# A change to a kernel

A Trainium2 kernel in raw Bass. Each change is traced through the code before it is run; then its result is given, and at the end why.

## The inputs

From the reference program:

~~~python
D_MODEL = 1024
BATCH = 1
SEQ = 256
DEPTH = 1
DEC_BATCH = 8
DEC_SEQ = 1
PAST_LEN = 2048
PAGE_SIZE = 128
D_CONV = D_MODEL
CONV_W = 3
D_SSM = D_MODEL
SSM_H = 16
SSM_GROUPS = D_SSM // SSM_H
STATE_N = 64
DT_MIN = 0.001
DT_MAX = 0.1
N_EXPERTS = 64
TOP_K = 8
N_ROUTE_GROUPS = 8
TOPK_GROUPS = 4
D_EXPERT = 256
D_SHARED = 256
ROUTED_SCALE = 2.5
LN_EPS = 1e-5
ALPHA = (2.0 * DEPTH) ** 0.25
BETA = (8.0 * DEPTH) ** -0.25
D_IN = 3 * D_CONV + D_SSM + 2 * D_MODEL
kernel_name = "hybrid_shortconv_s5_moe_decode_step"
F32 = jnp.float32
~~~

The reference program's inputs, by name, type and shape:

~~~text
x_prompt: float32 [1, 256, 1024]
x_sample: float32 [8, 1, 1024]
state_conv: float32 [1, 8, 2, 1024]
state_ssm_re: float32 [1, 8, 64, 64]
state_ssm_im: float32 [1, 8, 64, 64]
w_in: float32 [1, 1024, 6144]
b_in: float32 [1, 6144]
conv_w: float32 [1, 3, 1024]
w_conv_out: float32 [1, 1024, 1024]
a_re: float32 [1, 64, 64]
a_im: float32 [1, 64, 64]
log_dt: float32 [1, 64]
ssm_b_re: float32 [1, 64, 64, 16]
ssm_b_im: float32 [1, 64, 64, 16]
ssm_c_re: float32 [1, 64, 16, 64]
ssm_c_im: float32 [1, 64, 16, 64]
ssm_d: float32 [1, 1024]
w_glu: float32 [1, 1024, 1024]
b_glu: float32 [1, 1024]
w_ssm_out: float32 [1, 1024, 1024]
w_o: float32 [1, 1024, 1024]
ln1_g: float32 [1, 1024]
ln1_b: float32 [1, 1024]
w_router: float32 [1, 1024, 64]
router_bias: float32 [1, 64]
w_gate: float32 [1, 64, 1024, 256]
w_up: float32 [1, 64, 1024, 256]
w_down: float32 [1, 64, 256, 1024]
ws_gate: float32 [1, 1024, 256]
ws_up: float32 [1, 1024, 256]
ws_down: float32 [1, 256, 1024]
ln2_g: float32 [1, 1024]
ln2_b: float32 [1, 1024]
~~~

## The kernel

This version passes the check below. Parts that the changes do not touch are left out, as marked.

~~~python
from contextlib import ExitStack
import numpy as np
import concourse.bass as bass
from concourse import mybir
ALU = mybir.AluOpType
ACT = mybir.ActivationFunctionType
AX = mybir.AxisListType
F32 = mybir.dt.float32
I32 = mybir.dt.int32
BF16 = mybir.dt.bfloat16
P = 128
D = 1024
KC = D // P
LP = 256
NS = 8
T = LP + NS
G, H, N = 64, 16, 64
NT = G * N // P
PB = P // 32
SEG = 64
NSEG = LP // SEG
SS = NS // NSEG
ROW = SEG + SS
HC = KC // 2
E = 64
F = 256
FC = F // P
TOPK, RG, TOPG = 8, 8, 4
EG = E // RG
ROUTED_SCALE = 2.5
EPS = 1e-5
ALPHA = 2.0 ** 0.25
TC = 3
US, CG, XC, BG, GA, GB, CONV, GLU, SSM, OUT = (i * KC for i in range(10))
STRIPS = 10 * KC
RING = 4
UNIT = 2
UNITS = NT // UNIT
TURN_AT = 6
X_FROM = CG + 4
Y_AFTER = [35, 36, 38, 39, 41, 42, 44, 45]
X_PARTS = 4
V_BIN = 0
V_BGLU = V_BIN + 6 * KC
V_CW = V_BGLU + KC
V_D = V_CW + 3 * KC
V_LN = V_D + KC
V_ARE = V_LN + 4 * KC
V_AIM = V_ARE + NT
V_LDT = V_AIM + NT
V_RB = V_LDT + NT
NV = V_RB + E
EXP_C = [1.0 / 5040, 1.0 / 720, 1.0 / 120, 1.0 / 24, 1.0 / 6, 0.5, 1.0, 1.0]
LN2_HI, LN2_LO = 0.693359375, -2.12194440e-4
PI2_A, PI2_B, PI2_C = 6.28125, 1.9350051879882812e-03, 3.0199159819567e-07
MAGIC = 12582912.0
GONE = -1e30
class Steps:
    def __init__(self, eng, sem):
        self.eng, self.sem, self.n = eng, sem, 0
    def did(self, ins):
        ins.then_inc(self.sem, 1)
        self.n += 1
        return self.n
    def settle(self):
        self.eng.wait_ge(self.sem, self.n)
def build(nc, x_t, w_front, vecs, b_sm, c_sm, h0, conv_state, w_router, w_gu, w_dn,
          o_y, o_conv_p, o_conv_s, o_ssm_p, o_ssm_s):
    with ExitStack() as ctx:
        def sb(name, shape, dt=F32):
            return ctx.enter_context(nc.sbuf_tensor(name, shape, dt))
        def sem(name):
            return ctx.enter_context(nc.semaphore(name))
        def carve(flat, *shapes):
            at, out = 0, []
            for shape in shapes:
                n = int(np.prod(shape))
                names = "abcd"[:len(shape)]
                v = flat[:, at:at + n].rearrange(f"p ({' '.join(names)}) -> p {' '.join(names)}", **{m: k for m, k in zip(names, shape)})
                out.append(v)
                at += n
            assert at <= flat.shape[1], (at, flat.shape)
            return out
        SL = 64
        SLOTS = 4
        PAIRS = E // 2
        BIG = float(1 << 20)
        GU_BANK = 0
        SUM_BANKS = (1, 7, 4, 5)
        SUMS = len(SUM_BANKS)
        MEAN_BANK, SQUARE_BANK = (4, 2), (7, 6)
        SHARED_BANKS = (7, 4, 5, 1)
        LAST_BANKS = (3, 6, 1, 7, 0, 5, 4, 3)
        vec = sb("vec", [P, NV])
        ident = sb("ident", [P, P])
        ones = sb("ones", [P, P])
        tri = sb("tri", [P, P])
        tri16 = sb("tri16", [P, P], BF16)
        ones16 = sb("ones16", [P, P], BF16)
        mu = sb("mu", [P, 3, T])
        sml = sb("sml", [P, 24, NT])
# ... lines 102 to 104 left out
        xT = sb("xT", [P, KC, T])
        us = sb("us", [P, KC, T])
        cgb = sb("cgb", [P, KC, T])
        xcb = sb("xcb", [P, KC, T])
        bgb = sb("bgb", [P, KC, T])
        ring = sb("ring", [P, RING, KC, P])
# ... lines 111 to 127 left out
        top8, cmp, before, scores_t = carve(x_rows, (TC, RG, 8), (TC, RG, RG), (RG, RG), (2 * P,))
# ... lines 129 to 132 left out
        SLOT_PAIRS = ((4, 5), (0, 1), (2, 3))
        DOWN_PAIRS = ((4, 5), (0, 1), (2, 3), (7, 5), (0, 1), (2, 3))
# ... lines 135 to 139 left out
        S, = carve(s_flat.bitcast(BF16), (2, TC, 2 * SL))
        sw, = carve(sw_flat.bitcast(BF16), (2, T))
        pk, = carve(pk_flat.bitcast(BF16), (TC, E))
        wr_g = y_flat[:, D:D + KC * E].rearrange("p (k e) -> p k e", k=KC)
        HT = T - P
        logits_t = y_flat[:, D + KC * E:D + KC * E + HT]
        sw_last, channel_sum, sw_sums = carve(xT[:].rearrange("p k t -> p (k t)"), (T,), (T,), (2, T))
        meta, dest, gain, row_sum = carve(sml[:].rearrange("p a t -> p (a t)"), (2, 2), (2, 1), (2, 1), (2, 1))
        r_, x1, sq = xcb[:], cgb[:], us[:]
        acc = x1
        tok = [P, P, NS]
        x_dram = nc.dram_tensor("x_rows_dram", [T, D], F32, kind="Internal").ap()
        tokid = small[:, 0:TC]
        router_bias = sml[:, 23, 0:1]
        psum = ctx.enter_context(nc.psum_tensor("banks", [P, 8, 512], F32))
        Y_BANK = (4, 5)
        X_BANKS = (psum[:, 0:2], psum[:, 2:4], psum[:, 4:6])
        scores_in = psum[:].rearrange("p b f -> p (b f)")[:, 6 * 512 - E:6 * 512 - E + TC * E].rearrange("p (c e) -> p c e", c=TC)
        s_vec, s_b, s_c, s_h0, s_cst = (sem(n) for n in ("vec_loaded", "b_loaded", "c_loaded", "h0_loaded", "cst_loaded"))
        slot_loaded = [sem(f"slot{i}_loaded") for i in range(RING)]
        x_in = [sem(f"x_part{i}_loaded") for i in range(X_PARTS)]
        second_strip = [sem(f"second_strip_half{h}_loaded") for h in range(2)]
        strips_done = sem("strips_done")
        bank_free = [sem(f"bank{i}_free") for i in range(2)]
# ... lines 164 to 192 left out
        m_ready = sem("m_ready")
        conv_stored = sem("conv_stored")
        ssm_stored = sem("ssm_stored")
        centered = sem("centered")
        squared = sem("squared")
        stat_out = sem("stat_out")
        var_ready = sem("var_ready")
        std_ready = sem("std_ready")
        x1_ready = sem("x1_ready")
        logits_ready = sem("logits_ready")
        scores_ready = sem("scores_ready")
        gained = sem("router_gained")
        bias_out = sem("router_bias_out")
# ... lines 206 to 210 left out
        router_loaded = sem("router_loaded")
# ... lines 212 to 260 left out
        def over_segments(table, k):
            return table[:, UNIT * k:UNIT * k + UNIT].rearrange("p (o t) s -> p o t s", o=1).broadcast_to([P, NSEG, UNIT, SEG])
        def by_segments(ap):
            return ap.rearrange("p t (g s) -> p g t s", s=SEG)
        def half_prod(k, i):
            return (prod, prod_odd)[k // 2 % 2][:, k % 2, i].rearrange("p (g t s) -> p g t s", t=UNIT, s=SEG)
        def with_sine(c, u, r):
            return prod[:, c % 2, 2 * u + r].rearrange("p (g t s) -> p g t s", t=UNIT, s=SEG)
        def prompt_part(r, k):
            return xt[:, r, :, UNIT * k:UNIT * k + UNIT, 0:SEG]
        def samples(ap):
            return ap.rearrange("p t (g i) -> p g t i", i=SS)
        with nc.Block() as block:
            PER_TURN = 6
            TURNS = (PAIRS - 2) // PER_TURN
            MORE = (6, 5, 5, 6)
            MOST = TURNS + sum(MORE)
            assert 2 + PER_TURN * TURNS == PAIRS and len(MORE) == T // SL
            def n_turns(eng):
                eng.wait_ge(lists_ready, 1)
                return eng.value_load(rounds[0:1, 0:1], min_val=TURNS, max_val=MOST)
            HALVES = [slice(D // 2 * h, D // 2 * (h + 1)) for h in range(2)]
            @block.sync
            def _(sp):
                for i in range(X_PARTS):
                    part = slice(KC // X_PARTS * i, KC // X_PARTS * (i + 1))
                    sp.dma_start(xT[:, part], x_t[:, part]).then_inc(x_in[i], 16)
                    sp.dma_start(ring[:, 0, part], w_front[0, :, P * part.start:P * part.stop]).then_inc(x_in[i], 16)
                    if i == 0:
                        sp.dma_start(vec[:], vecs).then_inc(s_vec, 16)
                for h in range(2):
                    sp.dma_start(ring[:, 1, HC * h:HC * h + HC], w_front[1, :, P * HC * h:P * HC * (h + 1)]).then_inc(second_strip[h], 16)
                sp.dma_start(ring[:, 2], w_front[2]).then_inc(slot_loaded[2], 16)
                sp.dma_start(b_in_sm, b_sm).then_inc(s_b, 16)
                sp.dma_start(ring[:, 3], w_front[3]).then_inc(slot_loaded[3], 16)
                sp.dma_start(h0s, h0).then_inc(s_h0, 16)
                sp.dma_start(cst[:], conv_state).then_inc(s_cst, 16)
                sp.dma_start(cS, c_sm).then_inc(s_c, 16)
                def load_gu(s, w, halves=range(2)):
                    for h in halves:
                        sp.dma_start(gu[s][:, HC * h:HC * h + HC], w[:, HC * 2 * F * h:HC * 2 * F * (h + 1)]).then_inc(gu_in[s][h], 16)
                parts = [("gu", 2, 0), ("dn", 2, 0), ("gu", 3, 1), ("dn", 3, 1), ("gu", 0, 4), ("dn", 4, 2), ("gu", 4, 2), ("dn", 5, 3), ("gu", E, 3), ("dn", E, 6)]
                for n in range(RING, STRIPS):
                    sp.wait_ge(strips_done, n - RING + 1)
                    sp.dma_start(ring[:, n % RING], w_front[n]).then_inc(slot_loaded[n % RING], 16)
                    if n == CONV + RING:
                        sp.wait_ge(u_ready, 1)
                        sp.dma_start(o_conv_p, cgb[:, :, LP - 2:LP]).then_inc(conv_stored, 16)
                        sp.dma_start(o_conv_s[:, :, 0], cst[:, :, 1]).then_inc(conv_stored, 16)
                        sp.dma_start(o_conv_s[:, :, 1], cgb[:, :, LP:T]).then_inc(conv_stored, 16)
                    if n == GLU + 2:
                        sp.wait_ge(fin_ready, 4)
                        sp.dma_start(o_ssm_p, sml[:, 18:20]).then_inc(ssm_stored, 16)
                        sp.dma_start(o_ssm_s, h0s).then_inc(ssm_stored, 16)
                        sp.wait_ge(y_ready_ssm, KC)
                        sp.dma_start(wr, w_router).then_inc(router_loaded, 16)
                    if n > GLU + 2 and n % 2 == 0 and parts:
                        kind, e, s = parts.pop(0)
                        if s == 4:
                            sp.wait_ge(ssm_stored, 16 * 2)
                        if kind == "gu":
                            load_gu(s, w_gu[e])
                        else:
                            sp.dma_start(dn[s], w_dn[e]).then_inc(dn_in[s], 16)
                sp.wait_ge(strips_done, STRIPS)
                load_gu(5, w_gu[1])
                sp.dma_start(dn[4], w_dn[0]).then_inc(dn_in[4], 16)
                sp.wait_ge(stat_out, 2)
                sp.dma_start(dn[5], w_dn[1]).then_inc(dn_in[5], 16)
                sp.wait_ge(x1_scaled, KC)
                sp.dma_start(dn[7], w_dn[6]).then_inc(dn_in[7], 16)
                for c in range(TC):
# ... lines 333 to 339 left out
                def refill(it, slots, downs, experts):
                    for h, through in enumerate((gu_mid, gu_done)):
                        sp.wait_ge(through, it + 1)
                        for s, e in zip(slots, experts):
                            sp.dma_start(gu[s][:, HC * h:HC * h + HC], w_gu[bass.ds(e, 1), :, HC * 2 * F * h:HC * 2 * F * (h + 1)].rearrange("o p f -> (o p) f")).then_inc(gu_in[s][h], 16)
                    sp.wait_ge(dn_done, it + 1)
                    for s, e in zip(downs, experts):
                        if s is not None:
                            sp.dma_start(dn[s], w_dn[bass.ds(e, 1)].rearrange("o p f -> (o p) f")).then_inc(dn_in[s], 16)
# ... lines 349 to 362 left out
            def _(pool):
                st = Steps(pool, pool_own)
                st.did(pool.memset(ones[:], 1.0))
                st.did(pool.memset(ones16[:], 1.0))
                st.settle()
                pool.affine_select(out=ident[:], in_=ones[:], pattern=[[-1, P]], compare_op=ALU.is_equal,
                                   fill=0.0, base=0, channel_multiplier=1).then_inc(ident_ready, 1)
                pool.affine_select(out=tri[:], in_=ones[:], pattern=[[1, P]], compare_op=ALU.is_gt,
                                   fill=0.0, base=0, channel_multiplier=-1).then_inc(before_ready, 1)
                pool.wait_ge(s_c, 16)
                pool.tensor_scalar(cS[:, 1], cS[:, 1], -1.0, None, ALU.mult).then_inc(negc_ready, 1)
                for k in range(UNITS):
                    pool.wait_ge(demod_done, k + 1)
                    pool.tensor_tensor(prompt_part(0, k), half_prod(k, 0), half_prod(k, 1), ALU.add)
                    pool.tensor_tensor(prompt_part(1, k), half_prod(k, 2), half_prod(k, 3), ALU.subtract).then_inc(xt_made, 1)
                pool.wait_ge(bx_ready, 2 * UNITS)
                pool.tensor_scalar(c_re_neg, cS[:, 0], -1.0, None, ALU.mult).then_inc(negc_ready, 1)
                pool.wait_ge(scanned, 1)
                for r in range(2):
                    pool.tensor_copy(samples(h0s[:, r]), xt[:, r, :, :, SEG:ROW]).then_inc(fin_ready, 1)
                pool.wait_ge(router_loaded, 16)
                pool.wait_ge(y_ready_ssm, KC)
                for k in range(KC):
                    pool.tensor_scalar(wr_g[:, k], wr[:, k], vec[:, V_LN + k:V_LN + k + 1], None, ALU.mult).then_inc(gained, 1)
                pool.wait_ge(strips_done, STRIPS)
                pool.affine_select(out=before, in_=ones[:, 0:RG * RG].rearrange("p (g h) -> p g h", g=RG), pattern=[[1, RG], [-1, RG]],
                                   compare_op=ALU.is_gt, fill=0.0, base=0, channel_multiplier=0).then_inc(before_ready, 1)
                for b in range(2):
                    pool.wait_ge(bank_free[b], STRIPS // 2)
                for u in range(2):
                    pool.iota(iota[:, u].rearrange("p (a c b) -> p a c b", a=2, c=8), pattern=[[32, 2], [1 - 2 * u, 8], [8, 4]], base=7 * u,
                              channel_multiplier=0, allow_small_or_imprecise_dtypes=True).then_inc(iotas_ready, 1)
                pool.iota(tokid, pattern=[[P, TC]], base=1, channel_multiplier=1, allow_small_or_imprecise_dtypes=True).then_inc(iotas_ready, 1)
                pool.iota(token_no, pattern=[[1, T]], base=1, channel_multiplier=0, allow_small_or_imprecise_dtypes=True).then_inc(numbers_ready, 1)
                pool.wait_ge(rows_stored, 16 * TC)
                pool.wait_ge(gathers_cleared, 1)
                last_x = pool.to_reg(T - 1)
                def gather(u):
                    pool.sem_inc(rows_moved, 1)
                    pool.indirect_dma_start(x_rows, None, x_dram, bass.IndirectOffsetOnAxis(ap=idx[:, u:u + 1], axis=0),
                                            bounds_check=last_x, oob_is_err=False).then_inc(gathered[u], 16)
                for u in range(2):
                    pool.wait_ge(idx_ready, u + 1)
                    if u:
                        pool.wait_ge(turned, 1)
                    gather(u)
                turns = n_turns(pool)
                def gather_next(it, u):
                    pool.wait_ge(idx_ready, it + 3)
                    pool.wait_ge(turned, it + 2)
                    gather(u)
                with pool.Fori(0, turns) as q:
                    for k in range(PER_TURN):
                        gather_next(q * PER_TURN + k, k % 2)
            @block.scalar
            def _(act):
                act.wait_ge(before_ready, 1)
                act.activation(tri16[:], tri[:], ACT.Copy).then_inc(tri_ready, 1)
                act.wait_ge(angles_ready, 1)
                act.activation(sml[:, 8:10], sml[:, 8:10], ACT.Sin).then_inc(sines_ready, 1)
                act.wait_ge(s_vec, 16)
                def projected(n, out, func):
                    act.wait_ge(strips_done, n + 1)
                    act.activation(out[:, n % KC], psum[:, 6 + n % 2, 0:T], func,
                                   bias=vec[:, V_BIN + n:V_BIN + n + 1]).then_inc(bank_free[n % 2], 1)
                for n in range(US, TURN_AT):
                    projected(n, us, ACT.Identity)
# ... lines 430 to 446 left out
                act.activation(us[:], us[:], ACT.Gelu_apprx_tanh).then_inc(z_ready, 1)
                for n in range(GLU, SSM):
                    act.wait_ge(strips_done, n + 1)
                    act.activation(xcb[:, n % KC], psum[:, 6 + n % 2, 0:T], ACT.Sigmoid,
                                   bias=vec[:, V_BGLU + n % KC:V_BGLU + n % KC + 1]).then_inc(bank_free[n % 2], 1)
                def squares(nth, src):
                    for n in range(KC):
                        act.wait_ge(centered, nth * KC + n + 1)
                        act.activation(sq[:, n], src[:, n], ACT.Square).then_inc(squared, 1)
                    act.wait_ge(var_ready, nth + 1)
                    act.activation(mu[:, 1], mu[:, 0], ACT.Abs_reciprocal_sqrt).then_inc(std_ready, 1)
                squares(0, r_)
                act.activation(sml[0:1, 22, 0:1], ones[0:1, 0:1], ACT.Sigmoid)
                act.wait_ge(bias_out, 1)
                act.activation(router_bias, psum[:, 1, 0:1], ACT.Copy).then_inc(bias_ready, 1)
                act.wait_ge(scores_cleared, 1)
                act.wait_ge(bias_ready, 1)
                act.wait_ge(logits_scaled, 2)
                act.activation(scores_t[:, 0:HT], logits_t, ACT.Sigmoid, bias=router_bias).then_inc(scores_ready, 1)
                for n in range(KC):
                    act.wait_ge(x1_scaled, n + 1)
                    act.activation(x1[:, n], x1[:, n], ACT.Identity, bias=vec[:, V_LN + KC + n:V_LN + KC + n + 1]).then_inc(x1_ready, 1)
                for c in range(TC):
                    act.wait_ge(xrow_turned, c + 1)
                    act.activation(xrow[c][0:tok[c]], psum[0:tok[c], 2 * (c % 2):2 * (c % 2) + 2].rearrange("p b f -> p (b f)"), ACT.Copy).then_inc(xrow_ready, 1)
                act.wait_ge(picks_ready, 1)
                act.activation(x_rows.rearrange("p (k m) -> p k m", m=P), ones[:].rearrange("p (o m) -> p o m", o=1).broadcast_to([P, KC, P]),
                               ACT.Copy, scale=0.0).then_inc(gathers_cleared, 1)
                turns = n_turns(act)
                def rows_in(it):
                    act.wait_ge(turned, it)
                    act.activation(xg.rearrange("p (b k) s -> p b (k s)", b=2), psum[:, 2:4], ACT.Copy).then_inc(xg_ready, 1)
# ... lines 479 to 484 left out
                for n in range(KC):
                    act.activation(acc[:, n], x1[:, n], ACT.Copy, scale=ALPHA).then_inc(acc_ready, 1)
                def visit(it, u, first=False, last=False):
                    act.wait_ge(gu_done, it + 1)
                    if first:
# ... lines 490 to 497 left out
                    if last:
                        act.wait_ge(gain_ready, it + 1)
                        for h, half in enumerate(HALVES):
                            act.wait_ge(last_dn, h + 1)
                            act.activation(y_rest[:, half], psum[:, 4 + h, :], ACT.Copy, scale=gain[:, u]).then_inc(last_rows, 1)
                        return
                    act.wait_ge(dn_done, it + 1)
                    act.wait_ge(gain_ready, it + 1)
                    act.activation(y_terms[:, 0], psum[:, 4:6].rearrange("p b f -> p (b f)"), ACT.Copy, scale=gain[:, u]).then_inc(first_term, 1)
                    act.wait_ge(rest_ready, it + 1)
                    act.activation(y_terms[:, 1], y_rest, ACT.Copy).then_inc(second_term, 1)
# ... lines 509 to 514 left out
                for n in range(KC):
                    act.wait_ge(y_scaled, n + 1)
                    act.activation(x1[:, n], x1[:, n], ACT.Identity, bias=vec[:, V_LN + 3 * KC + n:V_LN + 3 * KC + n + 1]).then_inc(y_ready, 1)
            @block.vector
            def _(dve):
                st = Steps(dve, dve_own)
                def do(ins):
                    st.did(ins)
                    st.settle()
                V = vec
                a_re, a_im, ldt = (V[:, c:c + NT] for c in (V_ARE, V_AIM, V_LDT))
                S_ = [sml[:, i] for i in range(24)]
                dt_, ard, aid, mag, lr, li, fr, fi = S_[0:8]
                sin_, cos_, t0, t1, t2, t3 = S_[8:14]
                def exp(out, x):
                    do(dve.tensor_scalar(t0, x, 1.4426950408889634, MAGIC, ALU.mult, ALU.add))
                    do(dve.tensor_scalar(t0, t0, -MAGIC, None, ALU.add))
                    do(dve.tensor_scalar(t0, t0, -126.0, 127.0, ALU.max, ALU.min))
                    do(dve.scalar_tensor_tensor(t1, t0, -LN2_HI, x, ALU.mult, ALU.add))
                    do(dve.scalar_tensor_tensor(t1, t0, -LN2_LO, t1, ALU.mult, ALU.add))
                    do(dve.tensor_scalar(t2, t1, EXP_C[0], None, ALU.mult))
                    for c in EXP_C[1:-1]:
                        do(dve.scalar_tensor_tensor(t2, t2, c, t1, ALU.add, ALU.mult))
                    do(dve.tensor_scalar(t3.bitcast(I32), t0, 127.0, 8388608.0, ALU.add, ALU.mult))
                    do(dve.scalar_tensor_tensor(out, t2, EXP_C[-1], t3, ALU.add, ALU.mult))
# ... lines 540 to 570 left out
                def wide(v, m):
                    return v.rearrange("p (t o) -> p t o", o=1).broadcast_to([P, NT, m])
# ... lines 573 to 666 left out
                def turned_forward(k):
                    ct, sn = over_segments(cosT, k), over_segments(sinT, k)
                    g_re, g_im = prompt_part(0, k), prompt_part(1, k)
                    c = UNIT * k // PB
                    u = k % (PB // UNIT)
                    st.did(dve.tensor_tensor(with_sine(c, u, 0), g_im, sn, ALU.mult))
                    do(dve.tensor_tensor(with_sine(c, u, 1), g_re, sn, ALU.mult))
                    dve.tensor_tensor(g_re, g_re, ct, ALU.mult)
                    dve.tensor_tensor(g_im, g_im, ct, ALU.mult).then_inc(rot_done, 1)
                def skip_added(c):
                    dve.wait_ge(y_ready_ssm, c + 1)
                    y = psum[:, Y_BANK[c % 2], 0:T].rearrange("p (g s) -> p g s", s=ROW)
                    u_p = us[:, c, 0:LP].rearrange("p (g s) -> p g s", s=SEG)
                    u_s = us[:, c, LP:T].rearrange("p (g i) -> p g i", i=SS)
                    skip = V[:, V_D + c:V_D + c + 1]
                    dve.scalar_tensor_tensor(u_p, u_p, skip, y[:, :, 0:SEG], ALU.mult, ALU.add)
                    dve.scalar_tensor_tensor(u_s, u_s, skip, y[:, :, SEG:ROW], ALU.mult, ALU.add).then_inc(y_used, 1)
                def convolution():
                    for b in range(2):
                        dve.wait_ge(bank_free[b], BG // 2)
                    dve.wait_ge(s_cst, 16)
                    do(dve.tensor_tensor(cgb[:], cgb[:], xcb[:], ALU.mult))
                    dve.sem_inc(u_ready, 1)
                    def cw(k, n):
                        return V[:, V_CW + k * KC + n:V_CW + k * KC + n + 1]
# ... lines 692 to 702 left out
                    for b in range(2):
                        dve.wait_ge(bank_free[b], GA // 2)
                    do(dve.tensor_tensor(xcb[:], xcb[:], bgb[:], ALU.mult))
                    dve.sem_inc(v_ready, 1)
# ... lines 707 to 713 left out
                    skip_added(c_)
                for b in range(2):
                    dve.wait_ge(bank_free[b], CONV // 2)
                for n in range(CONV, GLU):
                    dve.wait_ge(strips_done, n + 1)
                    dve.tensor_tensor(bgb[:, n % KC], psum[:, 6 + n % 2, 0:T], gab[:, n % KC], ALU.mult).then_inc(bank_free[n % 2], 1)
                dve.wait_ge(z_ready, 1)
                dve.wait_ge(conv_stored, 16 * 3)
                for n in range(GLU, SSM):
                    dve.wait_ge(bank_free[n % 2], n // 2 + 1)
                    dve.tensor_tensor(cgb[:, n % KC], us[:, n % KC], xcb[:, n % KC], ALU.mult).then_inc(glu_ready, 1)
                for n in range(SSM, OUT):
                    c_ = n % KC
                    dve.wait_ge(strips_done, n + 1)
                    dve.tensor_tensor(gbb[:, c_], psum[:, 6 + n % 2, 0:T], gbb[:, c_], ALU.mult).then_inc(bank_free[n % 2], 1)
                    dve.wait_ge(bank_free[n % 2], n // 2 + 1)
                    dve.tensor_tensor(bgb[:, c_], gbb[:, c_], bgb[:, c_], ALU.add).then_inc(m_ready, 1)
                for n in range(OUT, STRIPS):
                    dve.wait_ge(strips_done, n + 1)
                    dve.scalar_tensor_tensor(xcb[:, n % KC], xT[:, n % KC], ALPHA, psum[:, 6 + n % 2, 0:T], ALU.mult, ALU.add).then_inc(bank_free[n % 2], 1)
                for b in range(2):
                    dve.wait_ge(bank_free[b], STRIPS // 2)
                def center(nth, src, n):
                    dve.wait_ge(stat_out, 2 * nth + 1)
                    dve.scalar_tensor_tensor(src[:, n], psum[:, MEAN_BANK[nth], 0:T], -1.0 / D, src[:, n], ALU.mult, ALU.add).then_inc(centered, 1)
                def deviation(nth):
                    dve.wait_ge(centered, KC * (nth + 1))
                    dve.wait_ge(stat_out, 2 * nth + 2)
                    do(dve.tensor_scalar(mu[:, 0], psum[:, SQUARE_BANK[nth], 0:T], 1.0 / D, EPS, ALU.mult, ALU.add))
                    dve.sem_inc(var_ready, 1)
                    dve.wait_ge(std_ready, nth + 1)
                    do(dve.scalar_tensor_tensor(mu[:, 2], mu[:, 1], -0.5, mu[:, 0], ALU.mult, ALU.mult))
                    do(dve.tensor_tensor(mu[:, 2], mu[:, 2], mu[:, 1], ALU.mult))
                    do(dve.scalar_tensor_tensor(mu[:, 0], mu[:, 2], 1.5, mu[:, 1], ALU.add, ALU.mult))
                biased, masked, left, picked = (rt[:, i] for i in range(4))
                gs, rank, cnt = (group[:, i] for i in range(3))
                total, cm, over = small[:, 30:33], small[:, 33:34], small[:, 34:38]
                def constants():
                    dve.memset(scores_t, 0.5).then_inc(scores_cleared, 1)
                    dve.wait_ge(iotas_ready, 3)
                    st.did(dve.memset(pk, 0.0))
                    st.did(dve.tensor_copy(val[:, :, :, 1, 0], tokid[:, 0:1].rearrange("p (c o) -> p c o", o=1).broadcast_to([P, TC, E])))
                    st.did(dve.memset(val[:, :, :, 1, 2], 0.0))
                    for c in range(TC):
                        st.did(dve.memset(val[:, c, :, 1, 1], float(P * c)))
                for n in range(KC):
                    center(0, r_, n)
                constants()
                deviation(0)
                dve.wait_ge(logits_ready, 1)
                for half, tokens in enumerate((slice(0, HT), slice(P, T))):
                    rows = slice(E * half, E * half + E)
                    dve.tensor_tensor(logits_t[rows], psum[rows, 0, 0:HT], mu[rows, 0, tokens], ALU.mult).then_inc(logits_scaled, 1)
                for n in range(KC):
                    dve.scalar_tensor_tensor(x1[:, n], r_[:, n], vec[:, V_LN + n:V_LN + n + 1], mu[:, 0], ALU.mult, ALU.mult).then_inc(x1_scaled, 1)
                dve.wait_ge(scores_turned, 1)
                rb = vec[:, V_RB:V_RB + E].rearrange("p (o e) -> p o e", o=1).broadcast_to([P, TC, E])
# ... lines 771 to 805 left out
                do(dve.tensor_reduce(cm, psum[:, 6, TC * E:TC * E + E], AX.X, ALU.max))
                def select(u, pair, nth):
                    p2 = pos[:, :, bass.ds(pair * 2, 2)]
                    dve.tensor_tensor(S[:, u].rearrange("p c (j s) -> p c j s", j=2),
                                      iota[:, u].rearrange("p (c j s) -> p c j s", c=1, j=1).broadcast_to([P, TC, 2, SL]),
                                      p2.rearrange("p c (j s) -> p c j s", s=1).broadcast_to([P, TC, 2, SL]), ALU.is_equal).then_inc(select_ready, 1)
                    dve.wait_ge(select_ready, nth)
                    dve.tensor_scalar(p2, p2, -float(SL), None, ALU.add).then_inc(shifted, 1)
                def number(u, base):
                    dve.wait_ge(dve_idx, base + 2)
                    dve.tensor_scalar(dest[:, u], meta[:, u, 1:2], 0.0, BIG, ALU.is_equal, ALU.mult).then_inc(dve_idx, 1)
                    dve.wait_ge(dve_idx, base + 3)
                    dve.scalar_tensor_tensor(idx[:, u:u + 1], meta[:, u, 1:2], -1.0, dest[:, u], ALU.add, ALU.add).then_inc(idx_ready, 1)
                def indices(u, base):
                    for j in range(2):
                        h = slice(SL * j, SL * j + SL)
                        dve.tensor_reduce(meta[h, u], psum[h, 6, 6 * j:6 * j + 6].rearrange("p (q v) -> p q v", q=2), AX.X, ALU.add).then_inc(dve_idx, 1)
                    number(u, base)
                for u in range(2):
# ... lines 825 to 859 left out
                def add(n, first, bank):
                    dve.wait_ge(combined, first + (n + 1))
                    dve.tensor_tensor(acc[:, n], acc[:, n], psum[:, bank, 0:T], ALU.add).then_inc(added, 1)
                def visit(it, u, before=None, last=False):
                    dve.wait_ge(idx_ready, it + 1)
                    dve.tensor_scalar(sw_last if last else sw[:, u], token_no, meta[:, u, 1:2], None, ALU.is_equal).then_inc(sw_ready, 1)
                    dve.tensor_copy(gain[:, u], meta[:, u, 0:1]).then_inc(gain_ready, 1)
                    if not last:
# ... lines 868 to 903 left out
                dve.wait_ge(shared_added, 1)
                dve.tensor_reduce(channel_sum, acc.rearrange("p k t -> p t k"), AX.X, ALU.add).then_inc(channels_summed, 1)
                for h, half in enumerate(HALVES):
                    dve.wait_ge(last_rows, h + 1)
# ... lines 908 to 916 left out
                for n in range(KC):
                    dve.scalar_tensor_tensor(x1[:, n], acc[:, n], vec[:, V_LN + 2 * KC + n:V_LN + 2 * KC + n + 1], mu[:, 0], ALU.mult, ALU.mult).then_inc(y_scaled, 1)
            @block.tensor
            def _(pe):
                def strip(n, rhs, rhs_ready=None, between=None):
                    if n >= 2:
                        pe.wait_ge(slot_loaded[n % RING], 16 * (n // RING + (0 if n % RING < 2 else 1)))
                        pe.wait_ge(bank_free[n % 2], n // 2)
                    for k in range(KC):
                        if rhs_ready is not None:
                            pe.wait_ge(rhs_ready, k + 1)
                        if n == 0 and k % (KC // X_PARTS) == 0:
                            pe.wait_ge(x_in[k // (KC // X_PARTS)], 16 * 2)
                        if n == 1 and k % HC == 0:
                            pe.wait_ge(second_strip[k // HC], 16)
                        ins = pe.matmul(psum[:, 6 + n % 2, 0:T], ring[:, n % RING, k], rhs[:, k], start=(k == 0), stop=(k == KC - 1))
                        if k == KC - 1:
                            ins.then_inc(strips_done, 1)
                        if between is not None:
                            between(k)
                def state_inputs(c, r):
                    nth = 4 * c + 2 * r
                    if r == 0:
                        pe.wait_ge(bank_free[c % 2], c // 2 + 1)
                    if nth > 1:
                        pe.wait_ge(bx_used, nth - 1)
                    for i in range(PB):
                        rows = slice(32 * i, 32 * i + 32)
                        ins = pe.matmul(X_BANKS[(nth + i // UNIT) % 3][:, i % UNIT, 0:T], bT[rows, r, c, :], us[rows, c, :], start=True, stop=True)
                        if i % UNIT == UNIT - 1:
                            ins.then_inc(bx_ready, 1)
# ... lines 948 to 961 left out
                def keep_warm(n, bank):
                    for _ in range(n):
                        pe.matmul(psum[:, bank, 0:P], ident[:], ident[:], start=True, stop=True)
# ... lines 965 to 976 left out
                    def inputs_between(k, n=n):
                        if k % HC == HC - 1:
                            state_inputs(n - X_FROM, k // HC)
# ... lines 980 to 990 left out
                for n in range(GLU, SSM):
                    strip(n, us)
                for n in range(SSM, OUT):
                    strip(n, cgb, rhs_ready=glu_ready if n == SSM else None)
                def column_sum(k, src, bank):
                    return pe.matmul(psum[:, bank, 0:T], ones[:], src[:, k], start=(k == 0), stop=(k == KC - 1))
                def sum_residual(k):
                    pe.wait_ge(bank_free[(OUT + k) % 2], (OUT + k) // 2 + 1)
                    return column_sum(k, r_, MEAN_BANK[0])
                for n in range(OUT, STRIPS):
                    strip(n, bgb, rhs_ready=m_ready if n == OUT else None)
                    if n > OUT:
                        sum_residual(n - 1 - OUT)
                sum_residual(KC - 1).then_inc(stat_out, 1)
                def sum_squares(nth):
                    for k in range(KC):
                        pe.wait_ge(squared, nth * KC + k + 1)
                        ins = column_sum(k, sq, SQUARE_BANK[nth])
                    ins.then_inc(stat_out, 1)
                pe.wait_ge(router_loaded, 16)
                for k in range(KC):
                    for half in range(2):
                        ins = pe.matmul(psum[E * half:E * half + E, 1, 0:1], wr[:, k], vec[:, V_LN + KC + k:V_LN + KC + k + 1], start=(k == 0), stop=(k == KC - 1))
                ins.then_inc(bias_out, 1)
                sum_squares(0)
                pe.wait_ge(gained, KC)
                for k in range(KC):
                    for half, tokens in enumerate((slice(0, HT), slice(P, T))):
                        ins = pe.matmul(psum[E * half:E * half + E, 0, 0:HT], wr_g[:, k], r_[:, k, tokens], start=(k == 0), stop=(k == KC - 1))
                ins.then_inc(logits_ready, 1)
                def turn_scores():
                    pe.wait_ge(scores_ready, 1)
                    for c, (half, at) in enumerate(((0, 0), (1, 0), (1, P))):
                        rows = slice(E * half, E * half + E)
                        ins = pe.transpose(scores_in[:, c], scores_t[rows, at:at + P], ident[rows, rows])
                    ins.then_inc(scores_turned, 1)
                def shared_in(f, first, end):
                    for k in range(first, end):
                        ins = pe.matmul(psum[:, SHARED_BANKS[f], 0:T], gu[3][:, k, f * P:f * P + P], x1[:, k], start=(k == 0), stop=(k == KC - 1))
                    if end == KC:
                        ins.then_inc(shared_gu, 1)
                    return ins
                def turn_x1(c, k):
                    return pe.transpose(psum[0:tok[c], 2 * (c % 2) + k // 4, (k % 4) * P:(k % 4) * P + P], x1[:, k, c * P:c * P + tok[c]], ident[:])
# ... lines 1035 to 1056 left out
                def select_part(u, q, out):
                    for c in range(TC):
                        ins = pe.matmul(psum[:, 6, 0:6], S[:, u, c], val[:, c, u * 2:u * 2 + 2, q], start=(c == 0), stop=(c == TC - 1))
                    ins.then_inc(out, 1)
                def select(u, pair):
                    for c in range(TC):
                        ins = pe.matmul(psum[:, 6, 0:12], S[:, u, c], val[:, c, bass.ds(pair * 2, 2)].rearrange("p e q v -> p (e q v)"), start=(c == 0), stop=(c == TC - 1))
                    ins.then_inc(selected, 1)
                def turn():
                    for k in range(KC):
                        ins = pe.transpose(psum[:, 2 + k // 4, (k % 4) * P:(k % 4) * P + P], x_rows[:, k * P:k * P + P], ident[:])
                    ins.then_inc(turned, 1)
# ... lines 1069 to 1087 left out
                def combine_chunk(n, u, bank, shared=False):
                    for term in range(3):
                        ins = pe.matmul(psum[:, bank, 0:T], y_terms[:, term, n * P:n * P + P], sw[:, u], start=(term == 0 and not shared), stop=(term == 2))
                    ins.then_inc(combined, 1)
                def shared_down(n, bank, alone=False):
                    for f in range(FC):
                        ins = pe.matmul(psum[:, bank, 0:T], dn[6][:, f, n * P:n * P + P], hT[:, f], start=(f == 0), stop=(alone and f == FC - 1))
                    return ins
                def combine(u, first, shared):
                    for n in range(KC):
                        if n >= SUMS:
                            pe.wait_ge(added, first + (n - SUMS + 2))
                        if n == shared:
                            pe.wait_ge(dn_in[6], 16)
                            shared_down(n, SUM_BANKS[n % SUMS])
                        combine_chunk(n, u, SUM_BANKS[n % SUMS], shared=(n == shared))
# ... lines 1104 to 1147 left out
                def turn_of_pairs(q, shared):
                    for k in range(1, 1 + PER_TURN):
                        visit(q * PER_TURN + k, k % 2, SLOT_PAIRS[k % 3], DOWN_PAIRS[k % 6], q * 32 + (16 * (k // 3) + 16), q * 16 + (16 if k == 3 else 32),
                              before=q * (PER_TURN * KC) + KC * (k - 1), gathers=q * 48 + 16 * ((k + 1) // 2 + 1), shared=k if shared else None)
# ... lines 1152 to 1159 left out
                def combine_last(n):
                    pe.wait_ge(last_rows, 1 + n // HC)
                    pe.matmul(psum[:, LAST_BANKS[n], 0:T], y_rest[:, n * P:n * P + P], sw_last, start=True, stop=True).then_inc(combined, 1)
                def mean_of(src, start=False, stop=False):
                    return pe.matmul(psum[:, MEAN_BANK[1], 0:T], ones[:], src, start=start, stop=stop)
# ... lines 1165 to 1179 left out
def kernel(x_prompt, x_sample, state_conv, state_ssm_re, state_ssm_im,
# ... lines 1181 to 1186 left out
    def a(x):
        return np.asarray(x)
    def chunks(v):
        return np.moveaxis(a(v).reshape(v.shape[:-1] + (KC, P)), -1, 0)
    def strips(w):
        return a(w).reshape(KC, P, -1, P).transpose(2, 1, 0, 3)
    def by_state(v):
        v = a(v).reshape(v.shape[:-2] + (NT, P))
        return np.moveaxis(v, -1, 0)
# ... lines 1196 to 1216 left out
    def experts_in(g, u, n):
        w = np.concatenate([a(g).reshape(n, KC, P, F), a(u).reshape(n, KC, P, F)], axis=3)
        return w.transpose(0, 2, 1, 3).reshape(n, P, KC * 2 * F)
    def experts_out(w, n):
        return a(w).reshape(n, FC, P, D).transpose(0, 2, 1, 3).reshape(n, P, FC * D)
# ... lines 1222 to 1236 left out
    for name in arrays:
        arrays[name] = np.ascontiguousarray(arrays[name])
        args[name] = nc.dram_tensor(name, arrays[name].shape, F32, kind="ExternalInput").ap()
    for name, shape in outs.items():
        args[name] = nc.dram_tensor(name, shape, F32, kind="ExternalOutput").ap()
# ... lines 1242 to 1252 left out
~~~

## The check

Each version is built for the chip and then run in the instruction-level simulator with its race detector on. The run must end, and the outputs must be finite and agree with the reference within bounds. A version can fail by a data race, a semaphore race, a deadlock, NaN or inf, wrong values, a read of memory that it has not written, or a refusal by the build. The simulator fills memory that was never written with NaN and refuses most reads of bytes that still belong to an earlier tile.

## Change 1, to the kernel above

~~~diff
--- before.py
+++ after.py
@@ -88,7 +88,7 @@
         GU_BANK = 0
         SUM_BANKS = (1, 7, 4, 5)
         SUMS = len(SUM_BANKS)
-        MEAN_BANK, SQUARE_BANK = (4, 2), (7, 6)
+        MEAN_BANK, SQUARE_BANK = (4, 2), (5, 6)
         SHARED_BANKS = (7, 4, 5, 1)
         LAST_BANKS = (3, 6, 1, 7, 0, 5, 4, 3)
         vec = sb("vec", [P, NV])
@@ -147,6 +147,7 @@
         meta, dest, gain, row_sum = carve(sml[:].rearrange("p a t -> p (a t)"), (2, 2), (2, 1), (2, 1), (2, 1))
         r_, x1, sq = xcb[:], cgb[:], us[:]
         acc = x1
+        strip_sums, weight_sum = (sml[:].rearrange("p a t -> p (a t)")[:, a:b] for a, b in ((0, KC * KC), (2 * NT, 2 * NT + KC)))
         tok = [P, P, NS]
         x_dram = nc.dram_tensor("x_rows_dram", [T, D], F32, kind="Internal").ap()
         tokid = small[:, 0:TC]
@@ -196,6 +197,8 @@
         centered = sem("centered")
         squared = sem("squared")
         stat_out = sem("stat_out")
+        weights_summed = sem("out_weights_summed")
+        mean_parts = sem("first_mean_parts_ready")
         var_ready = sem("var_ready")
         std_ready = sem("std_ready")
         x1_ready = sem("x1_ready")
@@ -270,6 +273,8 @@
             return xt[:, r, :, UNIT * k:UNIT * k + UNIT, 0:SEG]
         def samples(ap):
             return ap.rearrange("p t (g i) -> p g t i", i=SS)
+        def strip_count(n):
+            return 16 * (n // RING + (0 if n % RING < 2 else 1))
         with nc.Block() as block:
             PER_TURN = 6
             TURNS = (PAIRS - 2) // PER_TURN
@@ -302,6 +307,8 @@
                 parts = [("gu", 2, 0), ("dn", 2, 0), ("gu", 3, 1), ("dn", 3, 1), ("gu", 0, 4), ("dn", 4, 2), ("gu", 4, 2), ("dn", 5, 3), ("gu", E, 3), ("dn", E, 6)]
                 for n in range(RING, STRIPS):
                     sp.wait_ge(strips_done, n - RING + 1)
+                    if n - RING >= OUT:
+                        sp.wait_ge(weights_summed, n - RING - OUT + 1)
                     sp.dma_start(ring[:, n % RING], w_front[n]).then_inc(slot_loaded[n % RING], 16)
                     if n == CONV + RING:
                         sp.wait_ge(u_ready, 1)
@@ -323,6 +330,7 @@
                         else:
                             sp.dma_start(dn[s], w_dn[e]).then_inc(dn_in[s], 16)
                 sp.wait_ge(strips_done, STRIPS)
+                sp.wait_ge(weights_summed, KC)
                 load_gu(5, w_gu[1])
                 sp.dma_start(dn[4], w_dn[0]).then_inc(dn_in[4], 16)
                 sp.wait_ge(stat_out, 2)
@@ -450,6 +458,7 @@
                     act.activation(xcb[:, n % KC], psum[:, 6 + n % 2, 0:T], ACT.Sigmoid,
                                    bias=vec[:, V_BGLU + n % KC:V_BGLU + n % KC + 1]).then_inc(bank_free[n % 2], 1)
                 def squares(nth, src):
+                    act.activation(sml[0:1, 22, 0:1], ones[0:1, 0:1], ACT.Abs_reciprocal_sqrt)
                     for n in range(KC):
                         act.wait_ge(centered, nth * KC + n + 1)
                         act.activation(sq[:, n], src[:, n], ACT.Square).then_inc(squared, 1)
@@ -717,22 +726,44 @@
                 for n in range(CONV, GLU):
                     dve.wait_ge(strips_done, n + 1)
                     dve.tensor_tensor(bgb[:, n % KC], psum[:, 6 + n % 2, 0:T], gab[:, n % KC], ALU.mult).then_inc(bank_free[n % 2], 1)
+                do(dve.tensor_reduce(mu[:, 2], xT[:].rearrange("p k t -> p t k"), AX.X, ALU.add))
+                do(dve.tensor_scalar(mu[:, 2], mu[:, 2], ALPHA, None, ALU.mult))
                 dve.wait_ge(z_ready, 1)
                 dve.wait_ge(conv_stored, 16 * 3)
                 for n in range(GLU, SSM):
                     dve.wait_ge(bank_free[n % 2], n // 2 + 1)
                     dve.tensor_tensor(cgb[:, n % KC], us[:, n % KC], xcb[:, n % KC], ALU.mult).then_inc(glu_ready, 1)
+                def sum_weights(n):
+                    dve.wait_ge(slot_loaded[n % RING], strip_count(n))
+                    dve.tensor_reduce(strip_sums.rearrange("p (n k) -> p n k", n=KC)[:, n - OUT], ring[:, n % RING], AX.X, ALU.add).then_inc(weights_summed, 1)
+                def sum_inputs(first, end):
+                    for k in range(first, end):
+                        do(dve.scalar_tensor_tensor(mu[:, 2], bgb[:, k], weight_sum[:, k:k + 1], mu[:, 2], ALU.mult, ALU.add))
+                def residual(n):
+                    dve.wait_ge(strips_done, n + 1)
+                    dve.scalar_tensor_tensor(xcb[:, n % KC], xT[:, n % KC], ALPHA, psum[:, 6 + n % 2, 0:T], ALU.mult, ALU.add).then_inc(bank_free[n % 2], 1)
                 for n in range(SSM, OUT):
                     c_ = n % KC
                     dve.wait_ge(strips_done, n + 1)
                     dve.tensor_tensor(gbb[:, c_], psum[:, 6 + n % 2, 0:T], gbb[:, c_], ALU.mult).then_inc(bank_free[n % 2], 1)
                     dve.wait_ge(bank_free[n % 2], n // 2 + 1)
                     dve.tensor_tensor(bgb[:, c_], gbb[:, c_], bgb[:, c_], ALU.add).then_inc(m_ready, 1)
-                for n in range(OUT, STRIPS):
-                    dve.wait_ge(strips_done, n + 1)
-                    dve.scalar_tensor_tensor(xcb[:, n % KC], xT[:, n % KC], ALPHA, psum[:, 6 + n % 2, 0:T], ALU.mult, ALU.add).then_inc(bank_free[n % 2], 1)
+                    if n + 3 >= OUT:
+                        sum_weights(n + 3)
+                dve.wait_ge(m_ready, KC)
+                for n in range(OUT, STRIPS - 1):
+                    residual(n)
+                    if n + 3 < STRIPS:
+                        sum_weights(n + 3)
+                    if n + 3 == STRIPS - 1:
+                        dve.wait_ge(weights_summed, KC)
+                        do(dve.tensor_reduce(weight_sum, strip_sums.rearrange("p (n k) -> p k n", n=KC), AX.X, ALU.add))
+                        sum_inputs(0, 3)
+                    if n + 2 == STRIPS - 1:
+                        sum_inputs(3, KC)
+                        dve.sem_inc(mean_parts, 1)
                 for b in range(2):
-                    dve.wait_ge(bank_free[b], STRIPS // 2)
+                    dve.wait_ge(bank_free[b], STRIPS // 2 - b)
                 def center(nth, src, n):
                     dve.wait_ge(stat_out, 2 * nth + 1)
                     dve.scalar_tensor_tensor(src[:, n], psum[:, MEAN_BANK[nth], 0:T], -1.0 / D, src[:, n], ALU.mult, ALU.add).then_inc(centered, 1)
@@ -756,8 +787,14 @@
                     st.did(dve.memset(val[:, :, :, 1, 2], 0.0))
                     for c in range(TC):
                         st.did(dve.memset(val[:, c, :, 1, 1], float(P * c)))
-                for n in range(KC):
+                dve.wait_ge(stat_out, 1)
+                do(dve.scalar_tensor_tensor(mu[:, 1], xT[:, KC - 1], -ALPHA * D, psum[:, MEAN_BANK[0], 0:T], ALU.mult, ALU.add))
+                for n in range(KC - 1):
                     center(0, r_, n)
+                dve.wait_ge(strips_done, STRIPS)
+                dve.scalar_tensor_tensor(r_[:, KC - 1], mu[:, 1], -1.0 / D, psum[:, 6 + (STRIPS - 1) % 2, 0:T], ALU.mult, ALU.add).then_inc(centered, 1)
+                dve.wait_ge(centered, KC)
+                dve.sem_inc(bank_free[(STRIPS - 1) % 2], 1)
                 constants()
                 deviation(0)
                 dve.wait_ge(logits_ready, 1)
@@ -920,7 +957,7 @@
             def _(pe):
                 def strip(n, rhs, rhs_ready=None, between=None):
                     if n >= 2:
-                        pe.wait_ge(slot_loaded[n % RING], 16 * (n // RING + (0 if n % RING < 2 else 1)))
+                        pe.wait_ge(slot_loaded[n % RING], strip_count(n))
                         pe.wait_ge(bank_free[n % 2], n // 2)
                     for k in range(KC):
                         if rhs_ready is not None:
@@ -994,30 +1031,28 @@
                     strip(n, cgb, rhs_ready=glu_ready if n == SSM else None)
                 def column_sum(k, src, bank):
                     return pe.matmul(psum[:, bank, 0:T], ones[:], src[:, k], start=(k == 0), stop=(k == KC - 1))
-                def sum_residual(k):
-                    pe.wait_ge(bank_free[(OUT + k) % 2], (OUT + k) // 2 + 1)
-                    return column_sum(k, r_, MEAN_BANK[0])
                 for n in range(OUT, STRIPS):
+                    if n == STRIPS - 1:
+                        pe.wait_ge(mean_parts, 1)
+                        pe.matmul(psum[:, MEAN_BANK[0], 0:T], ones[:], mu[:, 2], start=True, stop=True).then_inc(stat_out, 1)
                     strip(n, bgb, rhs_ready=m_ready if n == OUT else None)
-                    if n > OUT:
-                        sum_residual(n - 1 - OUT)
-                sum_residual(KC - 1).then_inc(stat_out, 1)
                 def sum_squares(nth):
                     for k in range(KC):
                         pe.wait_ge(squared, nth * KC + k + 1)
                         ins = column_sum(k, sq, SQUARE_BANK[nth])
                     ins.then_inc(stat_out, 1)
+                sum_squares(0)
+                pe.wait_ge(router_loaded, 16)
+                pe.wait_ge(gained, KC)
+                for k in range(KC):
+                    for half, tokens in enumerate((slice(0, HT), slice(P, T))):
+                        ins = pe.matmul(psum[E * half:E * half + E, 0, 0:HT], wr_g[:, k], r_[:, k, tokens], start=(k == 0), stop=(k == KC - 1))
+                ins.then_inc(logits_ready, 1)
                 pe.wait_ge(router_loaded, 16)
                 for k in range(KC):
                     for half in range(2):
                         ins = pe.matmul(psum[E * half:E * half + E, 1, 0:1], wr[:, k], vec[:, V_LN + KC + k:V_LN + KC + k + 1], start=(k == 0), stop=(k == KC - 1))
                 ins.then_inc(bias_out, 1)
-                sum_squares(0)
-                pe.wait_ge(gained, KC)
-                for k in range(KC):
-                    for half, tokens in enumerate((slice(0, HT), slice(P, T))):
-                        ins = pe.matmul(psum[E * half:E * half + E, 0, 0:HT], wr_g[:, k], r_[:, k, tokens], start=(k == 0), stop=(k == KC - 1))
-                ins.then_inc(logits_ready, 1)
                 def turn_scores():
                     pe.wait_ge(scores_ready, 1)
                     for c, (half, at) in enumerate(((0, 0), (1, 0), (1, P))):
~~~

### Trace

1. Hunks in order.
 - `SQUARE_BANK` goes from (7, 6) to (5, 6): the first sum of squares moves to PSUM bank 5.
 - `strip_sums` and `weight_sum` are views of `sml`.
 - Semaphores `weights_summed` and `mean_parts` are added, and the helper `strip_count`.
 - Sync: loads of strips 76..79, and `load_gu(5)`, gain waits on `weights_summed`.
 - Scalar: `squares` begins with a one-element Abs_reciprocal_sqrt into `sml[0:1, 22, 0:1]`.
 - Vector: sums of `xT`, of the OUT weights and of `bgb` go into `mu[:, 2]`; the last residual is fused with its centering; `bank_free[1]` gets its last count from `sem_inc`.
 - Tensor: one mean matmul before strip 79 replaces eight `column_sum`s; the router bias matmuls go behind the logits.

2. Views. NT = 64*64/128 = 32, so `sml` has 24*32 = 768 elements per partition. `strip_sums` is 0..63 (rows 0 and 1), `weight_sum` is 64..71 (row 2). They do not overlap. Rows 18:20 (stored to `o_ssm_p`), 22 and 23 are clear. `meta, dest, gain, row_sum` use elements 0..9, written on the vector queue and much later. Rows 0..2 were `dt_`, `ard`, `aid`, set-up scratch of the same engine. Legal and disjoint.

3. Is the algebra right? Strip n holds [P, k, 128]; the reduction over 128 gives [P, 8] at `[:, n - OUT]`. The view "p (n k) -> p k n", reduced over n, gives `weight_sum[p, k]`, the sum of input row k*128+p over all 1024 outputs. `mu[:, 2]` is ALPHA times the sum of `xT` over k, plus the sum over k of `bgb[:, k] * weight_sum[:, k]`. The ones matmul adds the partitions, giving S, the sum of all residuals. For the last chunk, `mu[:, 1]` = S - ALPHA*D*x7; times -1/D plus PSUM gives ALPHA*x7 + psum - S/D. That is the centered residual. The fp32 rounding stays near that of the old sum.

4. Strip loads and a possible cycle. STRIPS = 80, OUT = 72.
 - First trips: vector n=69 sums strip 72 (`n + 3 >= OUT`), n=70 sums 73, n=71 sums 74. The load of 72 needs only `strips_done` 69, and vector at n=69 already waited for 70.
 - Middle: the load of 76 waits `weights_summed` 1, given at n=69. At n=72 vector runs `residual(72)` and sums 75; slot 3 needs 16*(18+1) = 304, and that load has no new wait. The load of 79 needs `strips_done` 76 and `weights_summed` 4, met at n=72.
 - Last: n=76 runs `residual(76)`, then waits slot 3 at 16*(19+1) = 320 for strip 79, then forms `weight_sum` and inputs 0..2. n=77 waits `strips_done` 78, adds inputs 3..7 and raises `mean_parts`. Tensor needs `mean_parts` only before strip 79, after issuing strip 78. Strip 78 needs `bank_free[0]` 39, from `residual(76)`. No cycle.

5. Is a slot overwritten under the new vector read? The load of n waits `weights_summed >= n - 75`, which counts sums through strip n-4. After the loop, sync waits for KC = 8, the number of sums (72..79), before `load_gu(5)` and later loads. Each slot has one load in flight on its semaphore, and the wait asks for the full 16, which the Trainium skill requires for landed data. Closed by `sp.wait_ge(weights_summed, KC)`.

6. Does `dn[4]`, loaded after `strips_done` 80, cut off the new reads of `bgb`? Those reads end, through `do`, before `dve.sem_inc(mean_parts, 1)`; strip 79 follows that on tensor, so `strips_done` 80 covers them even if the slot overlays `bgb`. The late read of `xT[:, KC - 1]` was at least as late in the old residual. `dn[5]` waits `stat_out` 2, which now needs all eight `squared`, so all eight `centered`.

7. `bank_free[1]`. Residuals stop at 78, so bank 0 reaches 40 and bank 1 reaches 39; the vector wait `STRIPS // 2 - b` asks 40 and 39. That also covers the writes of `r_` chunks 0..6 before `center`. Gpsimd asks 40 of both before its iotas, and `constants()` waits for three iotas. The fortieth count comes after `dve.wait_ge(centered, KC)` and before `constants()`, so that chain moves.

8. PSUM during the overlap. Tensor writes bank 7 (strip 79) while vector reads bank 4 in `center`: different banks. Bank 4 was last read in `skip_added`, ahead of every `m_ready`, for which tensor waits. Vector reads bank 7 only after `strips_done` 80. Next on tensor is `sum_squares(0)` into bank 5, with bank 5's `skip_added` reads long done. `deviation(0)` reads bank 5 after `stat_out` 2. Does `scores_in` collide? It starts at 6*512-64, in bank 5, but `turn_scores` waits `scores_ready`, which follows `logits_scaled`, which follows `deviation(0)`. Any `keep_warm` bank in lines 1035 to 1056 is unseen.

9. `us` and `mu`. Scalar now writes `sq` = `us` while strip 79 is running; strip 79 reads `bgb` and `ring`, and the GLU strips that read `us` are finished. `mu[:, 2]` is read by the mean matmul, and `stat_out` 1 precedes its rewriting. `mu[:, 1]` is read by the last fused instruction; scalar overwrites it only after `var_ready`, which follows `centered` 8. Each accumulation uses `do`, so the read-after-write that the Trainium skill calls unsafe on this engine is settled.

10. Bias matmuls. What did their old place order? `stat_out` 2 and `logits_ready` used to imply they were done. They read `wr` and `vec` and write bank 1. Scalar reads bank 1 only after `bias_out`. Logits are in bank 0, so vector's logit reads do not meet the bias writes. Could `dn[5]` or `dn[7]` overwrite `wr`? Those loads follow the first norm's last uses of `sq` and `r_`, and `wr` is loaded at GLU + 2, when `us` and `xcb` are in use. The placement of `wr` is in unprinted lines, so that remains a small risk. Later writes of bank 1 by `turn_x1` (bank 1 at c even, k >= 4) use `x1`, whose `x1_ready` comes after scalar's bias copy. Scalar waits `bias_out` after `squares(0)`, and tensor gets there with `gained` alone, so nothing stalls.

11. Dummy activation. `ones` was ordered for scalar by `before_ready`. Row 22 has no printed reader, and its writers are on scalar, which between this write and the Sigmoid one waits for `var_ready`, which follows the `squared` counts of its later activations. The value is 1, finite.

12. Operands. The new vector instructions are fp32 with at most one PSUM input; the matmul has ones [128,128] against [128,264], within one bank. The reduction of `xT` yields [P, 264], matching `mu[:, 2]`.

13. Weighing. The riskiest new access is vector's reading of `ring`, closed by the `weights_summed` waits on sync; next is the earlier mean, closed by `mean_parts`. No printed line shows a fault. The unseen parts are `wr`'s place, other uses of `mu`, and `keep_warm` on bank 5. The version is forecast to pass.

Verdict before the run: it passes the check (chance of passing: 84 in 100).

### Result

The version passed the check. It also gave the right result on a Trainium2 chip.

## Why change 1 passed

A near version failed with a data race:

~~~text
PsumBankConflict: PSUM bank conflict (core 0): DVE READ(banks) and the earlier PE WRITE(banks) both use PSUM bank 7, partitions 0-31, and nothing orders them: the earlier instruction is PE instruction #859 and engine DVE is only synchronized with PE instructions through #858.
Prior Instruction I-3731 :  PE Matmult wait:S[squared]>=1 out=[dt.float32@banks_set+3584:[[4096, 128], [1, 264]]] in=[dt.float32@us_set:[[2112, 128], [1, 264]], dt.float32@ones_set:[[128, 128], [1, 128]]] start_tensor_calc=True stop_tensor_calc=False tile_size=(128, 128) tile_position=(0, 0) 
[cut]
~~~

From that version to this one (the hunks that bear on the fault; 5 others are left out):

~~~diff
--- before.py
+++ after.py
@@ -89,5 +89,5 @@
         SUM_BANKS = (1, 7, 4, 5)
         SUMS = len(SUM_BANKS)
-        MEAN_BANK, SQUARE_BANK = (4, 2), (7, 6)
+        MEAN_BANK, SQUARE_BANK = (4, 2), (5, 6)
         SHARED_BANKS = (7, 4, 5, 1)
         LAST_BANKS = (3, 6, 1, 7, 0, 5, 4, 3)
~~~

The easiest place to break is the last chunk. Strip 79 leaves its product in bank `6 + (STRIPS - 1) % 2` = 7, and vector reads it only after `center` has finished chunks 0 to 6. Those earlier centers raise `centered`, scalar raises `squared`, and tensor, having issued strip 79, may begin `sum_squares(0)` at `squared` 1. Nothing makes the first of those matmuls wait for vector's read of bank 7.

`MEAN_BANK, SQUARE_BANK = (4, 2), (5, 6)` keeps this right: the first sum of squares goes to bank 5, whose earlier reads in `skip_added` precede every `m_ready`.

In the near version it was `(7, 6)`. Its message names the PE write waiting on `S[squared]>=1`, at `banks_set+3584` = 7*512, and a DVE read of bank 7 synchronized only through PE #858, likely strip 79's last matmul. The DVE instruction is cut; it is likely the fused write of `r_[:, KC - 1]`. `deviation(0)` waits for `stat_out` 2, so it does not fit.

In the earlier kernel bank 7 was safe because vector waited for `bank_free` 40 on both banks, so strip 79 was read before any `centered`.

The message states the missing order; the Trainium skill's rule is that two engines must not use one bank and quadrant at once. Beyond collision, the `start=True` write could replace strip 79's product.

The trace in hindsight. The forecast was right. Step 8 decided it: vector reads bank 7 after `strips_done` 80 while tensor goes on "into bank 5". It did not say that bank 7 would have raced. Step 10 is false in "tensor gets there with `gained` alone": tensor also waits for all eight `squared` and for `router_loaded` 16; none of these depends on `bias_out`, so its conclusion stands. The other recounted numbers hold: 304, 320, `weights_summed` 1 and 4, `bank_free` 40 and 39. Steps 8 and 10 left `keep_warm` and the place of `wr` open on left-out lines; the pass shows no fault from them in this version.

To carry over. When the last strip's PSUM read is moved behind work that releases the next matmul group, check that this group writes another bank or waits for that read.
